# A change to a kernel

A Trainium2 kernel in Tile. Each change is traced through the code before it is run; then its result is given, and at the end why.

## The inputs

From the reference program:

~~~python
D_MODEL = 2048
BATCH = 1
SEQ = 256
DEPTH = 1
CHUNK = 64
GLA_HEADS = 4
GLA_DK = D_MODEL // 2 // GLA_HEADS
GLA_DV = D_MODEL // GLA_HEADS
GLA_RANK = 16
GLA_TAU = 16.0
GMLP_BLOCK = 128
GMLP_GROUPS = 4
GMLP_DG = D_MODEL // GMLP_GROUPS
D_FF = ((8 * D_MODEL + 3 * 256 - 1) // (3 * 256)) * 256
PLE_DIM = 256
ALPHA = (2 * DEPTH) ** 0.25
BETA = (8 * DEPTH) ** -0.25
LN_EPS = 1e-5
SPLIT_SIZES = (
    GLA_HEADS * GLA_DK,
    GLA_HEADS * GLA_DK,
    GLA_HEADS * GLA_DV,
    GLA_HEADS * GLA_DV,
    GLA_HEADS * GLA_RANK,
    D_MODEL,
    D_MODEL,
    D_MODEL,
    D_MODEL,
)
D_IN = sum(SPLIT_SIZES)
kernel_name = "hybrid_gla_gmlp_deepnorm_block"
_first_inputs = setup_inputs
_narrow_inputs = setup_inputs
~~~

The reference program's inputs, by name, type and shape:

~~~text
x: float32 [1, 256, 2048]
p: float32 [1, 1, 256, 256]
ln0_g: float32 [2048]
ln0_b: float32 [2048]
w_in: float32 [1, 2048, 14400]
b_in: float32 [1, 14400]
w_f2: float32 [1, 4, 16, 256]
b_f2: float32 [1, 4, 256]
gla_norm_g: float32 [1, 4, 512]
gmlp_ln_g: float32 [1, 4, 512]
gmlp_ln_b: float32 [1, 4, 512]
w_s: float32 [1, 4, 128, 128]
b_s: float32 [1, 4, 128]
w_o: float32 [1, 2048, 2048]
ln1_g: float32 [1, 2048]
ln1_b: float32 [1, 2048]
w_gu: float32 [1, 2048, 11264]
w_down: float32 [1, 5632, 2048]
w_pg: float32 [1, 2048, 2048]
b_pg: float32 [1, 2048]
w_pu: float32 [1, 256, 2048]
ln2_g: float32 [1, 2048]
ln2_b: float32 [1, 2048]
~~~

## The kernel

This version passes the check below. Parts that the changes do not touch are left out, as marked.

~~~python
from collections import deque
from contextlib import ExitStack
import concourse.bass as bass
import concourse.tile as tile
from concourse import mybir
from concourse.masks import make_identity
from concourse._compat import with_exitstack
F32 = mybir.dt.float32
F32R = mybir.dt.float32r
AF = mybir.ActivationFunctionType
ALU = mybir.AluOpType
P = 128
D = 2048
S = 256
NT = S // P
KT = D // P
CH = 64
NCH = S // CH
H = 4
DK = 256
DV = 512
R = 16
DFF = 5632
# ... lines 24 to 33 stand in the diff
TAU = 16.0
C_Q, C_K, C_V, C_OG, C_FG, C_U, C_Z, C_GA, C_GB = (
    0, 1024, 2048, 4096, 6144, 6208, 8256, 10304, 12352)
@with_exitstack
def block_kernel(ctx: ExitStack, tc: tile.TileContext, x, p, ln0_g, ln0_b, w_in, b_in, w_f2, b_f2,
                 gla_norm_g, gmlp_ln_g, gmlp_ln_b, w_s, b_s, w_o, ln1_g, ln1_b, w_gu, w_down,
                 w_pg, b_pg, w_pu, ln2_g, ln2_b, out):
# ... lines 41 to 43 left out
    p, w_in, b_in, w_f2, b_f2 = p[0, 0], w_in[0], b_in[0], w_f2[0], b_f2[0]
    gla_g = gla_norm_g[0].rearrange("h v -> (h v)")
    gm_g = gmlp_ln_g[0].rearrange("h v -> (h v)")
    gm_b = gmlp_ln_b[0].rearrange("h v -> (h v)")
    w_s, b_s, w_o, w_gu, w_down = w_s[0], b_s[0], w_o[0], w_gu[0], w_down[0]
    w_pg, b_pg, w_pu = w_pg[0], b_pg[0], w_pu[0]
    ln1_g, ln1_b, ln2_g, ln2_b = ln1_g[0], ln1_b[0], ln2_g[0], ln2_b[0]
    const = ctx.enter_context(tc.tile_pool(name="const", bufs=1))
    big = ctx.enter_context(tc.tile_pool(name="big", bufs=NSLOT))
    tmp = ctx.enter_context(tc.tile_pool(name="tmp", bufs=4))
    sm = ctx.enter_context(tc.tile_pool(name="sm", bufs=4))
    pacc = ctx.enter_context(tc.tile_pool(name="pacc", bufs=5, space=bass.MemoryType.PSUM))
    paux = ctx.enter_context(tc.tile_pool(name="paux", bufs=3, space=bass.MemoryType.PSUM))
    def slot(name, dt=F32):
        return big.tile([P, 2048], dt, tag="big", name=name)
    def t2(name):
        return tmp.tile([P, CB], F32, tag="t2", name=name, bufs=NT2)
    def tr(name):
        return tmp.tile([P, CB], F32R, tag="t2", name=name, bufs=NT2)
# ... lines 63 to 66 left out
    class Feat:
        def __init__(self, name, per=8, lo_apart=True):
            self.name, self.per, self.tiles = name, per, {}
        def _tile(self, i):
            if i not in self.tiles:
                if self.per == 8:
                    self.tiles[i] = (slot(f"{self.name}h{i}", F32R), slot(f"{self.name}l{i}", F32R))
                else:
                    b = slot(f"{self.name}{i}", F32R)
                    self.tiles[i] = (b[:, :1024], b[:, 1024:])
            return self.tiles[i]
        def at(self, k, a=0, b=S, n=1):
            o = (k % self.per) * S
            return tuple(x[:, o + a:o + b] for x in self._tile(k // self.per))
        def group(self, k, n):
            o = (k % self.per) * S
            return tuple(x[:, o:o + n * S].rearrange("p (k s) -> p k s", s=S)
                         for x in self._tile(k // self.per))
    rows_t = {}
# ... lines 86 to 95 stand in the diff
            nc.sync.dma_start(xs[t][:, c * XC:(c + 1) * XC],
                              x[t * P:(t + 1) * P, c * XC:(c + 1) * XC])
    ident = const.tile([P, P], F32, name="ident")
    make_identity(nc, ident)
    mhalf = const.tile([P, 4], F32, name="mhalf")
    nc.vector.memset(mhalf, -0.5)
# ... lines 102 to 105 left out
    def load_rows(name, parts):
# ... lines 107 to 110 left out
        for key, src in parts:
            n = src.shape[0] // P
            eng = nc.scalar if name == "rows1" else nc.sync
            eng.dma_start(rows[r0:r0 + n, :], src.rearrange("(t q) -> t q", q=P))
            ROW[key] = (name, r0)
# ... lines 116 to 118 left out
    ROWS2 = [("bqk", b_in[0:2048]), ("bf2", b_f2.rearrange("h d -> (h d)")), ("ln1g", ln1_g),
             ("ln1b", ln1_b), ("bs", b_s.rearrange("g i -> (g i)")), ("bfg", b_in[C_FG:C_FG + P])]
    rows1 = load_rows("rows1", ROWS1)
    def col(key, i, n=P):
        name, r0 = ROW[key]
        return cols[name][:n, r0 + i:r0 + i + 1]
    steps = []
    halves = []
    G = {}
    jobs = deque()
    state = {"load": 0, "split": 0, "use": 0, "raw": 0, "hl": 0}
    limit = {"raw": 3, "hl": 4}
    pair_open = {}
    pending = []
    def flush():
        while pending:
            pending.pop()()
# ... lines 136 to 140 left out
    class Raw:
        def __init__(self):
            self.tile, self.left, self.name = None, 0, f"raw{len(halves)}"
    def add_half(raw, q, src, nk, ncol):
        halves.append((raw, q, src, nk, ncol))
        return len(halves)
    def add_step(split, use, need, free_raw=(), free_hl=None, hl=1):
        steps.append({"split": split, "use": use, "need": need, "free_raw": free_raw, "hl": hl,
                      "free_hl": 0, "out": None})
        i = len(steps) - 1
        if hl and free_hl is None:
            steps[i]["free_hl"] += 1
        return i
    def add_chunk(src, nk, ncol, consume, free_hl=None):
        if pair_open:
            raw, q = pair_open.pop("x"), 1
        else:
            raw, q = Raw(), 0
            pair_open["x"] = raw
        need = add_half(raw, q, src, nk, ncol)
        n = nk * ncol
        def split():
            return cut(raw.tile[:, q * 1024:q * 1024 + n], f"w{need}", n)
        return add_step(split, lambda w: consume(w[:, :n], w[:, 1024:1024 + n]), need,
                        (raw,) if q else (), free_hl)
    def cut(src, name, n=1024):
        w = slot(f"{name}_s", F32R)
        hi, lo = w[:, :n], w[:, 1024:1024 + n]
        if len(src.shape) == 3:
            hi, lo = (x.rearrange("p (a c) -> p a c", a=src.shape[1]) for x in (hi, lo))
        nc.scalar.activation(hi, src, AF.Copy)
        nc.vector.tensor_tensor(out=lo, in0=src, in1=hi.bitcast(F32), op=ALU.subtract)
        return w
    def load_one():
        raw, q, src, nk, ncol = halves[state["load"]]
        if raw.tile is None:
            raw.tile = slot(raw.name)
            state["raw"] += 1
        nc.sync.dma_start(raw.tile[:, q * 1024:q * 1024 + nk * ncol].rearrange(
# ... lines 180 to 184 left out
    def split_one():
        st = steps[state["split"]]
# ... lines 187 to 189 left out
        state["hl"] += st["hl"]
        state["raw"] -= len(st["free_raw"])
        state["split"] += 1
    def split_ready():
        return state["split"] < len(steps) and (
            state["hl"] + steps[state["split"]]["hl"] <= limit["hl"])
    def ahead(nload, nsplit):
        while state["load"] < min(nload, len(halves)):
            load_one()
        while state["split"] < min(nsplit, len(steps)):
            split_one()
    pre = {}
    def before(c, fn):
        pre.setdefault(c, []).append(fn)
    def later(n, fn):
        before(state["use"] + n, fn)
    def consume(c):
        assert c == state["use"] and c < state["split"], (c, state)
        st = steps[c]
        st["use"](st["out"])
        state["hl"] -= st["free_hl"]
        state["use"] = c + 1
    def pump(upto=None):
        end = len(steps) if upto is None else upto
        while state["use"] < end:
# ... lines 215 to 217 left out
            while True:
                if state["split"] <= c or split_ready():
                    if state["split"] < len(steps):
# ... lines 221 to 223 left out
                        continue
# ... lines 225 to 229 left out
    def wcols(w, c0, n=CB):
        return w[:, c0:c0 + n].rearrange("(kt p) c -> p kt c", p=P)
    def mm3(ps, xh, xl, wh, wl, start, stop, **kw):
        nc.tensor.matmul(ps, lhsT=xh, rhs=wh, start=start, stop=False, **kw)
        nc.tensor.matmul(ps, lhsT=xl, rhs=wh, start=False, stop=False, **kw)
        nc.tensor.matmul(ps, lhsT=xh, rhs=wl, start=False, stop=stop, **kw)
    def token_block(src, nk, xT, evac, name, held=None, halves=False):
        flush()
# ... lines 238 to 240 left out
        def one(i, n, t, c0=0, c1=CB, ps=None):
            hi, lo = st["w"][i]
            ps = st["ps"][t] if ps is None else ps
# ... lines 244 to 251 left out
        def mk(i):
            def consume(hi, lo):
                if i == 0:
                    st["ps"] = [acc(f"{name}_{t}") for t in range(NT)]
# ... lines 256 to 259 left out
                if final:
                    if keep:
                        evac(0, st["ps"][0])
                    else:
                        jobs.append(lambda: evac(0, st["ps"][0]))
                if not keep:
                    one(i, size(i), 1)
                elif i == h1_ - 1 and halves:
                    for j in range(2):
# ... lines 269 to 275 stand in the diff
                if final and not halves:
                    jobs.append(lambda: evac(1, st["ps"][1]))
            return consume
        for i in range(nchunk):
            keep = h0_ <= i < h1_
            n = add_chunk(src[:, i * KC:i * KC + size(i), :], size(i), CB, mk(i),
                          keep if keep else None)
            if keep and i == h1_ - 1:
                steps[n]["free_hl"] += h1_ - h0_
    def sums(xT, s, name):
        full = slot(f"{name}_full")
        per = xT.per
        for k in range(0, 2 * s, per):
            n = min(per, 2 * s - k)
            h, l = xT.group(k, n)
            nc.vector.tensor_tensor(out=full[:, k * S:(k + n) * S].rearrange("p (k s) -> p k s", s=S),
                                    in0=h.bitcast(F32), in1=l.bitcast(F32), op=ALU.add)
        v = full[:, :2 * s * S].rearrange("p (k o t m) -> p k o t m", o=2, t=2, m=P)
        a11, a12, a21, a22 = v[:, :, 0, 0], v[:, :, 1, 0], v[:, :, 0, 1], v[:, :, 1, 1]
        n = 4 * s * P
        f = slot(f"{name}_f")
        q = f[:, :n].rearrange("p (i k m) -> p i k m", i=4, m=P)
        nc.vector.scalar_tensor_tensor(out=q[:, 0], in0=a21, scalar=-1.0, in1=a22, op0=ALU.mult,
                                       op1=ALU.subtract)
        nc.vector.scalar_tensor_tensor(out=q[:, 1], in0=q[:, 0], scalar=-1.0, in1=a11, op0=ALU.mult,
                                       op1=ALU.subtract)
        nc.vector.tensor_tensor(out=q[:, 2], in0=a11, in1=a21, op=ALU.subtract)
        nc.vector.tensor_tensor(out=q[:, 3], in0=a12, in1=q[:, 1], op=ALU.subtract)
        if 2 * n <= 2048:
            w = slot(f"{name}_s", F32R)
            hi, lo = w[:, :n], w[:, 1024:1024 + n]
        else:
            hi, lo = slot(f"{name}_sh", F32R)[:, :n], slot(f"{name}_sl", F32R)[:, :n]
        nc.scalar.activation(hi, f[:, :n], AF.Copy)
        nc.vector.tensor_tensor(out=lo, in0=f[:, :n], in1=hi.bitcast(F32), op=ALU.subtract)
        return tuple(x.rearrange("p (i k m) -> p i k m", i=4, m=P) for x in (hi, lo))
    def pair_block(srcs, nk, xT, evacs, name, s, sT):
        npair = nk // 2
        st, B, wb = {}, {}, {}
        left = {"C11": npair, "C21": npair, "C12": npair, "C22": npair - s}
# ... lines 316 to 319 left out
        def mul(key, x, w):
            first = key not in B
            if first:
                B[key] = acc(f"{name}_{key}")
            ps = B[key]
            for j, ((xh, xl), (wh, wl)) in enumerate(zip(x, w)):
                for n, (a, b) in enumerate(((xh, wh), (xl, wh), (xh, wl))):
                    nc.tensor.matmul(ps, lhsT=a, rhs=b, start=first and j == 0 and n == 0,
                                     stop=n == 2, skip_group_check=True)
        def seed(key):
            B[key] = acc(f"{name}_{key}")
            with tc.high_priority(offset=SOON):
                nc.scalar.activation(B[key], B["C12"], AF.Copy)
        def keep(key, nm):
            st[nm] = t2(f"{name}_{nm}")
            with tc.high_priority(offset=SOON):
                nc.scalar.activation(st[nm], B[key], AF.Copy)
# ... lines 337 to 343 left out
        def done(key):
            left[key] -= 1
            if left[key] == 0:
                t, c = int(key[1]) - 1, int(key[2]) - 1
                jobs.append(lambda: evacs[c](t, B[key], st.get({"C21": "v", "C22": "p7"}.get(key))))
        def q(i, j, n=1):
            return raws[i].tile[:, j * CB:(j + n) * CB]
        def sa(i):
            add_half(raws[i], 0, srcs[0][:, 2 * i:2 * i + 2, :], 2, CB)
            need_of[i] = add_half(raws[i], 1, srcs[1][:, 2 * i:2 * i + 2, :], 2, CB)
# ... lines 354 to 392 left out
        def sd(i):
# ... lines 394 to 428 left out
        else:
            todo = [flush] + [f for x in zip(c0, c1) for f in x]
# ... lines 431 to 433 left out
    def soon(n, fn):
        before(len(steps) + n, fn)
    def pairs(w, c0, xT, evac, name, s, sT, bs=(0, 2), vecs=()):
        for b in bs:
            for key, src, o in vecs:
                soon(8, lambda key=key, src=src, o=o, b=b: rowvec(key, src, o, b))
            pair_block((wcols(w, c0 + b * CB), wcols(w, c0 + (b + 1) * CB)), KT, xT,
                       (evac(b), evac(b + 1)), f"{name}{b}", s, sT)
    def rstd_of(var, n, name, eps_scale=None):
        v = sm.tile([P, 4], F32, tag="rs", name=f"{name}_v", bufs=6)
        if eps_scale is None:
            nc.vector.tensor_scalar(out=v[:, :n], in0=var, scalar1=EPS, scalar2=None, op0=ALU.add)
        else:
            nc.vector.tensor_scalar(out=v[:, :n], in0=var, scalar1=eps_scale, scalar2=EPS,
                                    op0=ALU.mult, op1=ALU.add)
        r = sm.tile([P, 4], F32, tag="rs", name=f"{name}_r", bufs=6)
        nc.gpsimd.tensor_tensor(out=r[:, :n], in0=v[:, :n], in1=mhalf[:, :n], op=ALU.pow)
        return r
    def ln_stats_part(stats, j, src):
        nc.vector.bn_stats(out=stats[:, j, :], in_=src)
    def ln_finish(stats, n, name):
        mv = sm.tile([P, 2], F32, tag="mv", name=f"{name}_mv", bufs=6)
        nc.vector.bn_aggr(out=mv, in_=stats[:, :n, :])
        return mv, rstd_of(mv[:, 1:2], 1, name)
    def stats_tile(name):
        return sm.tile([P, 4, 6], F32, tag="st", name=name, bufs=6)
    def transpose4(src, name):
        ps = aux(name)
        for i in range(4):
            nc.tensor.transpose(ps[:, i * P:(i + 1) * P], src[:, i * P:(i + 1) * P], ident)
        return ps
    def split_to(src, xT, k0, t, eng=nc.vector):
        oh, ol = (x[:, :, t * P:(t + 1) * P] for x in xT.group(k0, 4))
        pv = src.rearrange("p (k s) -> p k s", s=P)
        nc.scalar.activation(oh, pv, AF.Copy)
        eng.tensor_tensor(out=ol, in0=pv, in1=oh.bitcast(F32), op=ALU.subtract)
    def affine(eng, out, in_, key, k):
        if eng is nc.scalar:
            nc.scalar.activation(out, in_, AF.Identity, bias=col(key + "b", k), scale=col(key + "g", k))
        else:
            eng.tensor_scalar(out=out, in0=in_, scalar1=col(key + "g", k),
                              scalar2=col(key + "b", k), op0=ALU.mult, op1=ALU.add)
    def turn_gain(ps, key, c, name, eng):
        a = t2(name)
        for i in range(4):
            sl = slice(i * P, (i + 1) * P)
            affine(eng, a[:, sl], ps[:, sl], key, c * 4 + i)
        return a
    def ln_turn(src, xT, t, c, key, name):
        ps = transpose4(src[t][:, c * CB:(c + 1) * CB], f"{name}_ps{t}_{c}")
        a = turn_gain(ps, key, c, f"{name}_{t}_{c}", nc.scalar if c == 3 else nc.vector)
        split_to(a, xT, c * 4, t)
    def pair_ps(src, k0, name):
        ps = aux(f"{name}_ps{k0}")
        for i in range(2):
            for t in range(NT):
                nc.tensor.transpose(ps[:, i * S + t * P:i * S + (t + 1) * P],
                                    src[t][:, (k0 + i) * P:(k0 + i + 1) * P], ident)
        return ps
    def pair_gain(ps, k0, key, name, eng):
        a = t2(f"{name}_{k0}")
        for i in range(2):
            sl = slice(i * S, (i + 1) * S)
            affine(eng, a[:, sl], ps[:, sl], key, k0 + i)
        return a
    def pair_split(a, xT, k0):
        xh, xl = xT.at(k0, 0, 2 * S)
        nc.scalar.activation(xh, a, AF.Copy)
        nc.vector.tensor_tensor(out=xl, in0=a, in1=xh.bitcast(F32), op=ALU.subtract)
    def ln_norm(src, dst, st, name):
        mv, r = ln_finish(st, 4, name)
# ... lines 505 to 511 stand in the diff
            nc.gpsimd.tensor_tensor(out=y, in0=y, in1=bt, op=ALU.add)
    h0 = xs
    h0T = Feat("h0T")
    st0 = [stats_tile(f"st0_{t}") for t in range(NT)]
    def turn_rows(name, rows):
        ps = aux(f"{name}_ps")
# ... lines 518 to 520 left out
        ps = aux(name)
# ... lines 522 to 524 left out
    def wf_job():
        wf = G["wf"] = slot("wf")[:64, :H * DK]
# ... lines 527 to 529 left out
    def ws_job():
        ws = t2("ws")
        nc.sync.dma_start(ws.rearrange("p (g j) -> p g j", g=4), w_s.rearrange("g i j -> i g j"))
        ps = aux("wsT_ps")
        for g in range(4):
            nc.tensor.transpose(ps[:, g * P:(g + 1) * P], ws[:, g * P:(g + 1) * P], ident)
        wt = t2("wsT")
        nc.scalar.activation(wt, ps, AF.Copy)
# ... lines 538 to 555 stand in the diff
    before(14, lambda: turn_rows("rows2", G["rows2"]))
    before(14, wf_job)
    before(26, ws_job)
    def start():
        mv, r, nb = [None] * NT, [None] * NT, [None] * NT
        def stats(t, c0, c1):
            for c in range(c0, c1):
                ln_stats_part(st0[t], c, xs[t][:, c * CB:(c + 1) * CB])
        def norm_dve(t):
            nb[t] = sm.tile([P, 1], F32, tag="nb", name=f"ln0_nb{t}")
            nc.vector.scalar_tensor_tensor(out=nb[t], in0=mv[t][:, 0:1], scalar=-1.0,
                                           in1=r[t][:, 0:1], op0=ALU.mult, op1=ALU.mult)
            nc.vector.tensor_scalar(out=h0[t][:, :1024], in0=h0[t][:, :1024], scalar1=mv[t][:, 0:1],
                                    scalar2=r[t][:, 0:1], op0=ALU.subtract, op1=ALU.mult)
        def norm_act(t):
            for c in (2, 3):
                sl = slice(c * CB, (c + 1) * CB)
                nc.scalar.activation(h0[t][:, sl], h0[t][:, sl], AF.Identity, bias=nb[t],
                                     scale=r[t][:, 0:1])
        def quad(t, c=0):
            return transpose4(h0[t][:, c * CB:(c + 1) * CB], f"h0t_ps{t}_{c}")
# ... lines 577 to 596 left out
        split_to(a0, h0T, 0, 0, nc.gpsimd)
        q1 = quad(1)
        ps = pair_ps(h0, 4, "h0t")
# ... lines 600 to 602 left out
        split_to(a1, h0T, 0, 1, nc.gpsimd)
        pair_split(a, h0T, 4)
        consume(0)
        for c in range(1, 8):
            k0 = 2 * c + 4
            if k0 < KT:
# ... lines 609 to 612 left out
            if k0 < KT:
                a = pair_gain(ps, k0, "ln0", "h0t", nc.vector if c % 2 else nc.scalar)
                ahead(c + 4, c + 2)
                pair_split(a, h0T, k0)
# ... lines 617 to 621 left out
    def fg_consume(i):
        def consume(hi, lo):
# ... lines 624 to 626 left out
            for k in range(8):
                kk = i * 8 + k
                mm3(ps, hi[:, k * P:(k + 1) * P], lo[:, k * P:(k + 1) * P],
                    *h0T.at(kk), kk == 0, kk == KT - 1)
# ... lines 631 to 634 left out
    for i in range(2):
        add_chunk(wcols(w_in, C_FG, P)[:, i * 8:(i + 1) * 8, :], 8, P, fg_consume(i))
    def decay_logits():
        G["qk"] = [slot("qT"), slot("kT")]
        G["dec"] = [slot("dmn"), slot("dlg")]
        mn, lg = G["dec"]
        for i in range(4):
# ... lines 642 to 646 left out
            for j in range(2):
                tl = 2 * i + j
                pj = ps[:, j * S:(j + 1) * S]
                nc.scalar.activation(lg[:, tl * S:(tl + 1) * S], pj, AF.Abs,
                                     bias=col("bf2", tl))
                nc.vector.tensor_scalar(out=mn[:, tl * S:(tl + 1) * S], in0=pj,
                                        scalar1=col("bf2", tl), scalar2=0.0,
                                        op0=ALU.add, op1=ALU.min)
    def decay_log(i):
        lg = G["dec"][1]
        sl = slice((i % 2) * 1024, (i % 2 + 1) * 1024)
        if i < 2:
            nc.scalar.activation(lg[:, sl], lg[:, sl], AF.Exp, scale=-1.0)
        else:
            nc.scalar.activation(lg[:, sl], lg[:, sl], AF.Ln, bias=1.0)
    def decay_scan(tl):
        mn, lg = G["dec"]
        for n in range(NCH):
            a = slice(tl * S + n * CH, tl * S + (n + 1) * CH)
            nc.vector.tensor_tensor_scan(out=mn[:, a], data0=mn[:, a], data1=lg[:, a],
                                         initial=0.0, op0=ALU.add, op1=ALU.subtract)
    def decay_ends():
        cum = G["dec"][0].rearrange("p (t n c) -> p t n c", n=NCH, c=CH)
        be = const.tile([P, 8, NCH], F32, name="be")
        nc.vector.tensor_copy(be, cum[:, :, :, CH - 1])
        es = const.tile([P, 8, NCH, NCH], F32, name="es")
        nc.vector.memset(es, 0.0)
        for m in range(NCH - 1):
            nc.vector.tensor_copy(es[:, :, m, m + 1], be[:, :, m + 1])
# ... lines 676 to 683 stand in the diff
        sl = slice(i * 1024, (i + 1) * 1024)
# ... lines 685 to 691 stand in the diff
            later(n, lambda i=i: decay_log(i))
        for i in range(8):
            later(9 + i, lambda i=i: decay_scan(i))
        later(17, decay_ends)
        for i in range(2):
            later(18 + 2 * i, lambda i=i: decay_exp(i))
    def feat_block(c0, evac, name):
        st = {}
        src = wcols(w_in, c0)
        def mk(i):
            def consume(hi, lo):
                if i == 0:
                    st["ps"] = [pacc.tile([P, CB], F32, tag="acc", name=f"{name}_{t}")
                                for t in range(2)]
                for k in range(KC):
                    kk = i * KC + k
                    for f in range(4):
                        o = k * CB + f * P
                        ps = st["ps"][f // 2][:, (f % 2) * S:(f % 2 + 1) * S]
                        mm3(ps, hi[:, o:o + P], lo[:, o:o + P], *h0T.at(kk),
                            kk == 0 and f % 2 == 0, kk == KT - 1, skip_group_check=True)
                if i == KT // KC - 1:
                    for f in range(2):
                        jobs.append(lambda f=f: evac(f, st["ps"][f]))
            return consume
        for i in range(KT // KC):
            add_chunk(src[:, i * KC:(i + 1) * KC, :], KC, CB, mk(i))
    def q_evac(b):
        def evac(f, ps):
            for j in range(2):
                tl = b * 4 + f * 2 + j
                nc.scalar.activation(G["qk"][0][:, tl * S:(tl + 1) * S], ps[:, j * S:(j + 1) * S],
                                     AF.Identity, bias=col("bqk", tl))
        return evac
    def k_evac(b):
        def evac(f, ps):
            for j in range(2):
                tl = b * 4 + f * 2 + j
                nc.vector.scalar_tensor_tensor(
                    out=G["qk"][1][:, tl * S:(tl + 1) * S], in0=ps[:, j * S:(j + 1) * S],
                    scalar=col("bqk", 8 + tl),
                    in1=G["dec"][1][:, tl * S:(tl + 1) * S], op0=ALU.add, op1=ALU.mult)
            if b == 1 and f == 1:
                for h in range(H):
                    jobs.append(lambda h=h: gla_query(h))
                    jobs.append(lambda h=h: gla_scores(h))
                    jobs.append(lambda h=h: gla_out(h))
        return evac
# ... lines 740 to 743 left out
    def gla_query(h):
        if h == 0:
            G["g3"] = slot("g3")
        u = h % 2
        hs = slice(2 * h, 2 * h + 2)
        g3, es = G["g3"], G["es"]
# ... lines 750 to 753 left out
        for m in (0, 2):
            nc.vector.tensor_tensor(out=kp[:, :, m, :], in0=kT[:, :, m, :],
                                    in1=es[:, hs, m, m + 1].unsqueeze(2).broadcast_to([P, 2, CH]),
                                    op=ALU.mult)
            nc.scalar.activation(kp[:, :, m + 1, :], kT[:, :, m + 1, :], AF.Copy)
        nc.scalar.activation(qs[:, :, 0, :], qT[:, :, 1, :], AF.Copy)
        for n in (2, 3):
            nc.vector.tensor_tensor(out=qs[:, :, n - 1, :], in0=qT[:, :, n, :],
                                    in1=es[:, hs, 1, n].unsqueeze(2).broadcast_to([P, 2, CH]),
                                    op=ALU.mult)
    def gla_scores(h):
# ... lines 765 to 770 left out
        ps = aux(f"sc_ps{h}")
# ... lines 772 to 782 left out
        for r, a, b in ((P, CH, S), (P, S + 3 * CH, 2 * S), (CH, 0, CH),
                        (CH, S + 2 * CH, S + 3 * CH)):
            nc.scalar.activation(sc[:r, a:b], ps[:r, a:b], AF.Copy, scale=DK ** -0.5)
        sh, sl = tr(f"sch{h}"), tr(f"scl{h}")
        nc.scalar.activation(sh, sc, AF.Copy)
        nc.vector.tensor_tensor(out=sl, in0=sc, in1=sh.bitcast(F32), op=ALU.subtract)
        G["sc", h] = tuple(x.rearrange("p (j i) -> p j i", j=2) for x in (sh, sl))
    def gla_out(h):
        if h == 0:
            G["ya"] = [slot(f"ya{t}") for t in range(NT)]
        (sh, sl), (vh, vl), ya = G["sc", h], G["v"], G["ya"]
        gbc = rowvec("glag", gla_g, 0, h)
        hs = slice(h * DV, (h + 1) * DV)
        ss = sm.tile([P, 4], F32, tag="ss", name=f"ss{h}")
        pso = []
        for t in range(NT):
            po = aux(f"o_ps{h}_{t}")
            for j in range(t + 1):
                ts = slice(t * P, (t + 1) * P)
                mm3(po, sh[:, j, ts], sl[:, j, ts], vh[j][:, hs], vl[j][:, hs], j == 0, j == t)
            junk = t2(f"sq{h}_{t}")
# ... lines 804 to 806 left out
        for t in range(NT):
            nc.vector.scalar_tensor_tensor(out=ya[t][:, hs], in0=pso[t], scalar=r[:, t:t + 1],
                                           in1=gbc, op0=ALU.mult, op1=ALU.mult)
    def biased(t, ps, key, src, c0, b, add=None):
        a = t2(f"a_{key}{b}_{t}")
        if add is not None:
            nc.vector.tensor_tensor(out=a, in0=ps, in1=add, op=ALU.add)
            ps = a
        nc.vector.tensor_tensor(out=a, in0=ps, in1=rowvec(f"b_{key}", src, c0, b), op=ALU.add)
        return a
    def og_evac(b):
        def evac(t, ps, add=None):
            a = biased(t, ps, "og", b_in, C_OG, b, add)
            nc.scalar.activation(a, a, AF.Silu)
# ... lines 821 to 828 stand in the diff
    n_act = len(steps) - 2
# ... lines 830 to 835 stand in the diff
                G["yb"] = [slot(f"yb{t}") for t in range(NT)]
            a = biased(t, ps, "z", b_in, C_Z, b, add)
            nc.scalar.activation(a, a, AF.Gelu)
            st = stats_tile(f"zst{b}_{t}")
# ... lines 840 to 849 stand in the diff
                nc.scalar.activation(ah, a, AF.Copy)
                nc.vector.tensor_tensor(out=al, in0=a, in1=ah.bitcast(F32), op=ALU.subtract)
                w.extend((ah, al))
            def mix():
                ah, al = w
                po = aux(f"sg{b}_{t}")
                gs = slice(b * P, (b + 1) * P)
                mm3(po, wsT[0][:, gs], wsT[1][:, gs], ah, al, True, True)
                nc.scalar.activation(G["yb"][t][:, b * CB:(b + 1) * CB], po, AF.Identity,
                                     bias=col("bs", b))
# ... lines 860 to 866 stand in the diff
            nc.scalar.activation(a, a, fn)
# ... lines 868 to 874 stand in the diff
            if "mT" not in G:
                G["mT"] = Feat("mT")
            a = biased(t, ps, "ga", b_in, C_GA, b, add)
            nc.scalar.activation(a, a, AF.Sigmoid)
            cs = slice(b * CB, (b + 1) * CB)
            nc.vector.tensor_tensor(out=a, in0=a, in1=G["ya"][t][:, cs], op=ALU.mult)
            nc.vector.tensor_tensor(out=a, in0=a, in1=G["yb"][t][:, cs], op=ALU.add)
            def tr():
                split_to(transpose4(a, f"mtp{b}_{t}"), G["mT"], b * 4, t)
            jobs.append(tr)
        return evac
    before(len(steps), lambda: limit.update(raw=3, hl=4))
    pairs(w_in, C_GA, h0T, ga_evac, "ga", S_GA, s0, (0,), [("b_ga", b_in, C_GA)])
    soon(2, lambda: rowvec("b_ga", b_in, C_GA, 2))
    for b in range(2, 4):
        token_block(wcols(w_in, C_GA + b * CB), KT, h0T, ga_evac(b), f"ga{b}")
    st1 = [stats_tile(f"st1_{t}") for t in range(NT)]
    def wo_evac(b):
        def evac(t, ps, add=None):
            r = h0[t][:, b * CB:(b + 1) * CB]
            nc.vector.scalar_tensor_tensor(out=r, in0=r, scalar=ALPHA, in1=ps, op0=ALU.mult, op1=ALU.add)
            if add is not None:
                nc.vector.tensor_tensor(out=r, in0=r, in1=add, op=ALU.add)
            ln_stats_part(st1[t], b, r)
# ... lines 899 to 905 stand in the diff
        def __init__(self, x):
            self.x = x
        def at(self, k, a=0, b=S):
            return tuple(x[:, k * S + a:k * S + b] for x in self.x)
    def p_job():
        pT = tr("pT0"), tr("pT1")
# ... lines 912 to 914 left out
        ps = aux("pT_ps")
# ... lines 916 to 920 left out
        nc.vector.tensor_tensor(out=pT[1], in0=ps, in1=pT[0].bitcast(F32), op=ALU.subtract)
    before(len(steps) - 16, p_job)
    def pu_evac(b):
        def evac(t, ps):
            if "pu" not in G:
                G["pu"] = [slot(f"pu{t}") for t in range(NT)]
            nc.scalar.activation(G["pu"][t][:, b * CB:(b + 1) * CB], ps, AF.Copy)
        return evac
    for b in range(4):
        token_block(wcols(w_pu, b * CB), 2, lambda: G["pT"], pu_evac(b), f"pu{b}")
    n_pu = len(steps)
    h1T = {}
    def h1T_get():
        return h1T["x"]
    def turn1(t, c):
        if "x" not in h1T:
            h1T["x"] = Feat("h1T")
        ln_turn(h0, h1T["x"], t, c, "ln1", "h1t")
    for c in range(4):
        before(n_pu - 2 + c // 2, lambda c=c: turn1(0, c))
        before(n_pu + 1 + min(c, 2), lambda c=c: turn1(1, c))
    r1 = h0
    def s1():
        return G["s1"]
    def pg_evac(b):
        def evac(t, ps, add=None):
            cs = slice(b * CB, (b + 1) * CB)
            a = biased(t, ps, "pg", b_pg, 0, b, add)
            nc.scalar.activation(a, a, AF.Sigmoid)
            nc.vector.tensor_tensor(out=a, in0=a, in1=G["pu"][t][:, cs], op=ALU.mult)
            nc.vector.scalar_tensor_tensor(out=r1[t][:, cs], in0=r1[t][:, cs], scalar=ALPHA, in1=a,
                                           op0=ALU.mult, op1=ALU.add)
        return evac
    silu_t = {}
    def gate_evac(j):
        def evac(t, ps, add=None):
            a = t2(f"gt{j}_{t}")
            if add is not None:
                nc.vector.tensor_tensor(out=a, in0=ps, in1=add, op=ALU.add)
                ps = a
            nc.scalar.activation(a, ps, AF.Silu)
            silu_t[(j, t)] = a
        return evac
    def up_evac(j, part, k0):
        def evac(t, ps, add=None):
            if ("act", part) not in G:
                G["act", part] = Feat(f"act{part}_", 4)
            act = G["act", part]
            a = silu_t.pop((j, t))
            if add is not None:
                u = t2(f"up{j}_{t}")
                nc.vector.tensor_tensor(out=u, in0=ps, in1=add, op=ALU.add)
                ps = u
            nc.vector.tensor_tensor(out=a, in0=a, in1=ps, op=ALU.mult)
            def tr():
                split_to(transpose4(a, f"atp{j}_{t}"), act, k0, t)
            jobs.append(tr)
        return evac
    st2 = [sm.tile([P, 8, 6], F32, tag="st8", name=f"st2_{t}", bufs=2) for t in range(NT)]
    def load_gb2():
        G["gb2"] = [slot(f"gb2_{i}") for i in range(2)]
        nc.sync.dma_start(G["gb2"][0], ln2_g.partition_broadcast(P))
        nc.sync.dma_start(G["gb2"][1], ln2_b.partition_broadcast(P))
    def ln2_out(t):
# ... lines 985 to 987 left out
        nb = sm.tile([P, 1], F32, tag="nb", name=f"ln2_nb{t}")
        nc.vector.scalar_tensor_tensor(out=nb, in0=mv[:, 0:1], scalar=-1.0, in1=r[:, 0:1],
                                       op0=ALU.mult, op1=ALU.mult)
        for c in (3, 0, 1, 2):
            sl = slice(c * CB, (c + 1) * CB)
            if c == 3:
                nc.scalar.activation(y[:, sl], y[:, sl], AF.Identity, bias=nb, scale=r[:, 0:1])
                nc.gpsimd.tensor_tensor(out=y[:, sl], in0=y[:, sl], in1=g[:, sl], op=ALU.mult)
                nc.gpsimd.tensor_tensor(out=y[:, sl], in0=y[:, sl], in1=b[:, sl], op=ALU.add)
            else:
                nc.vector.scalar_tensor_tensor(out=y[:, sl], in0=y[:, sl], scalar=mv[:, 0:1],
                                               in1=g[:, sl], op0=ALU.subtract, op1=ALU.mult)
                nc.vector.scalar_tensor_tensor(out=y[:, sl], in0=y[:, sl], scalar=r[:, 0:1],
                                               in1=b[:, sl], op0=ALU.mult, op1=ALU.add)
            if c != 3:
# ... lines 1003 to 1012 stand in the diff
                if b == 3 and c1 == CB:
                    ln2_out(t)
        return evac
# ... lines 1016 to 1042 stand in the diff
        pump(n_act)
    pump()
    run_jobs(100)
_INS = ["x", "p", "ln0_g", "ln0_b", "w_in", "b_in", "w_f2", "b_f2", "gla_norm_g", "gmlp_ln_g",
        "gmlp_ln_b", "w_s", "b_s", "w_o", "ln1_g", "ln1_b", "w_gu", "w_down", "w_pg", "b_pg",
        "w_pu", "ln2_g", "ln2_b"]
_OUTS = [((1, 256, 2048), "float32")]
def kernel(**inputs):
# ... lines 1051 to 1062 left out
    for i, (shape, dtype) in enumerate(_OUTS):
# ... lines 1064 to 1070 left out
~~~

## The check

Each version is built for the chip and then run in the instruction-level simulator with its race detector on. The run must end, and the outputs must be finite and agree with the reference within bounds. A version can fail by a data race, a semaphore race, a deadlock, NaN or inf, wrong values, a read of memory that it has not written, or a refusal by the build. The simulator fills memory that was never written with NaN and refuses most reads of bytes that still belong to an earlier tile. Tile gives a tile its slot at its first write; tiles of one tag take their slots in the order in which the code first writes them, while other ready work may be reordered; a deadlock over slots is found when the kernel is built. The race detector takes semaphore waits and drains, with what follows from them, as order. Queue order serves between TensorE's matmuls and transposes, except in the row-tile case below; on another engine it does not order a compute instruction's write after an earlier compute instruction's read, whatever the distance. It also counts as data races, when nothing orders them, two engines on one PSUM bank and 32-partition quadrant, reads included; two matmuls from different row tiles of one tiling mode into one bank and quadrant; and two Pool instructions in which different Q7 cores both read or both write the same 16 partitions, the cores being counted from each operand's start partition. A wait on an engine's compute instruction covers its earlier compute instructions. Most reads of SBUF or PSUM bytes last written under another tensor's name are refused, padding included.

## Change 1, to the kernel above

~~~diff
--- before.py
+++ after.py
@@ -24,10 +24,10 @@
 CB = 512
 XC = 1024
 KC = 2
-S_IN, S_Z, S_GA, S_PG, S_FF = 2, 0, 2, 2, 3
+S_V, S_IN, S_U0, S_GA, S_WO, S_PG, S_FF, S_DN = 2, 2, 0, 2, 2, 0, 3, 1
 SOON = 150
-NSLOT = 21
-NT2 = 9
+NSLOT = 22
+NT2 = 7
 ET = mybir.EngineType
 ALPHA = 2.0 ** 0.25
 EPS = 1e-5
@@ -86,10 +86,19 @@
     def rowvec(key, src, c0, b):
         k = key, b // 2
         if k not in rows_t:
-            rows_t[k] = tmp.tile([P, 2 * CB], F32, tag="bc", name=f"{key}{b // 2}", bufs=3)
+            rows_t[k] = tmp.tile([P, 2 * CB], F32, tag="bc", name=f"{key}{b // 2}", bufs=2)
             o = c0 + b // 2 * 2 * CB
             nc.sync.dma_start(rows_t[k], src[o:o + 2 * CB].partition_broadcast(P))
         return rows_t[k][:, b % 2 * CB:(b % 2 + 1) * CB]
+    def row2(name, srcs, i, b):
+        k = name, b // 2
+        if k not in rows_t:
+            rows_t[k] = slot(f"{name}r{b // 2}")
+            for j, src in enumerate(srcs):
+                o = b // 2 * 1024
+                nc.sync.dma_start(rows_t[k][:, j * 1024:(j + 1) * 1024],
+                                  src[o:o + 1024].partition_broadcast(P))
+        return rows_t[k][:, i * 1024 + b % 2 * CB:i * 1024 + (b % 2 + 1) * CB]
     xs = [slot(f"xs{t}") for t in range(NT)]
     for t in range(NT):
         for c in range(D // XC):
@@ -269,7 +278,7 @@
                         ps = st["ps"][1] if j == 0 else acc(f"{name}_1b")
                         for ii in range(h0_, h1_):
                             one(ii, size(ii), 1, j * 256, (j + 1) * 256, ps)
-                        evac(1, ps, j)
+                        evac(1, ps, half=j)
                 elif i == h1_ - 1:
                     for ii in range(h0_, h1_):
                         one(ii, size(ii), 1)
@@ -505,7 +514,7 @@
         nc.vector.tensor_scalar(out=dst, in0=src, scalar1=mv[:, 0:1], scalar2=r[:, 0:1],
                                 op0=ALU.subtract, op1=ALU.mult)
     def residual(g, b, c, name):
-        gt, bt = rowvec(f"{name}g", g, 0, c), rowvec(f"{name}b", b, 0, c)
+        gt, bt = (row2(name, (g, b), i, c) for i in range(2))
         for t in range(NT):
             y = h0[t][:, c * CB:(c + 1) * CB]
             nc.gpsimd.tensor_tensor(out=y, in0=y, in1=gt, op=ALU.mult)
@@ -538,18 +547,32 @@
         nc.vector.memset(wt.rearrange("p (g i) -> p g i", g=4)[CH:P, :, 0:CH], 0.0)
         nc.scalar.activation(wsT[0], wt, AF.Copy)
         nc.vector.tensor_tensor(out=wsT[1], in0=wt, in1=wsT[0].bitcast(F32), op=ALU.subtract)
+    def s0():
+        return G["s0"]
     def v_evac(b):
         def evac(t, ps, add=None):
             if "v" not in G:
                 G["v"] = [[slot(f"v{i}_{tt}", F32R) for tt in range(NT)] for i in range(2)]
             a = t2(f"av{b}_{t}")
+            if add is not None:
+                nc.vector.tensor_tensor(out=a, in0=ps, in1=add, op=ALU.add)
+                ps = a
             nc.vector.tensor_tensor(out=a, in0=ps, in1=rowvec("bv", b_in, C_V, b), op=ALU.add)
             vh, vl = (x[t][:, b * CB:(b + 1) * CB] for x in G["v"])
             nc.scalar.activation(vh, a, AF.Copy)
             nc.vector.tensor_tensor(out=vl, in0=a, in1=vh.bitcast(F32), op=ALU.subtract)
         return evac
-    for b in range(4):
+    for b in range(2):
         token_block(wcols(w_in, C_V + b * CB), KT, h0T, v_evac(b), f"v{b}", held=(0, 2) if b == 0 else None)
+    if S_V:
+        before(len(steps) - 4, lambda: G.update(s0=sums(h0T, S_V, "sv")))
+        before(len(steps), lambda: limit.update(raw=4, hl=5))
+        pairs(w_in, C_V, h0T, v_evac, "v", S_V, s0, (2,), [("bv", b_in, C_V)])
+        flush()
+        before(len(steps), lambda: limit.update(raw=3, hl=4))
+    else:
+        for b in range(2, 4):
+            token_block(wcols(w_in, C_V + b * CB), KT, h0T, v_evac(b), f"v{b}")
     for c in range(4):
         before(30 + 5 * c, lambda c=c: residual(ln0_g, ln0_b, c, "ln0"))
     before(10, lambda: G.update(rows2=load_rows("rows2", ROWS2)))
@@ -676,8 +699,8 @@
             for n in range(m + 2, NCH):
                 nc.vector.tensor_tensor(out=es[:, :, m, n], in0=es[:, :, m, n - 1], in1=be[:, :, n],
                                         op=ALU.add)
-        nc.scalar.activation(es, es, AF.Exp, scale=1.0 / TAU)
         G["es"], G["be"] = es, be
+        later(3, lambda: nc.scalar.activation(es, es, AF.Exp, scale=1.0 / TAU))
     def decay_exp(i):
         (mn, lg), be = G["dec"], G["be"]
         n = 4 * NCH
@@ -685,7 +708,7 @@
         bev = be.rearrange("p t n -> p (t n)")[:, i * n:(i + 1) * n].unsqueeze(2).broadcast_to([P, n, CH])
         m = mn[:, sl].rearrange("p (g c) -> p g c", c=CH)
         nc.vector.tensor_tensor(out=m, in0=bev, in1=m, op=ALU.subtract)
-        nc.scalar.activation(lg[:, sl], mn[:, sl], AF.Exp, scale=1.0 / TAU)
+        later(3, lambda: nc.scalar.activation(lg[:, sl], mn[:, sl], AF.Exp, scale=1.0 / TAU))
     def decay_steps():
         later(2, decay_logits)
         for i, n in enumerate((4, 5, 7, 8)):
@@ -821,8 +844,6 @@
             y = G["ya"][t][:, b * CB:(b + 1) * CB]
             nc.vector.tensor_tensor(out=y, in0=y, in1=a, op=ALU.mult)
         return evac
-    def s0():
-        return G["s0"]
     soon(4, lambda: rowvec("b_og", b_in, C_OG, 0))
     for b in range(2):
         token_block(wcols(w_in, C_OG + b * CB), KT, h0T, og_evac(b), f"og{b}")
@@ -830,6 +851,8 @@
     before(len(steps) - 3, lambda: G.update(s0=sums(h0T, S_IN, "s0")))
     before(len(steps), lambda: limit.update(raw=4, hl=5))
     pairs(w_in, C_OG, h0T, og_evac, "og", S_IN, s0, (2,), [("b_og", b_in, C_OG)])
+    def gm_row(i, b):
+        return row2("gm", (gm_g, gm_b), i, b)
     def z_evac(b):
         def evac(t, ps, add=None):
             if b == 0 and t == 0:
@@ -840,10 +863,10 @@
             nc.vector.bn_stats(out=st[:, 0, :], in_=a)
             mv, r = ln_finish(st, 1, f"zln{b}_{t}")
             nc.vector.scalar_tensor_tensor(out=a, in0=a, scalar=mv[:, 0:1],
-                                           in1=rowvec("gmg", gm_g, 0, b), op0=ALU.subtract,
+                                           in1=gm_row(0, b), op0=ALU.subtract,
                                            op1=ALU.mult)
             nc.vector.scalar_tensor_tensor(out=a, in0=a, scalar=r[:, 0:1],
-                                           in1=rowvec("gmb", gm_b, 0, b), op0=ALU.mult, op1=ALU.add)
+                                           in1=gm_row(1, b), op0=ALU.mult, op1=ALU.add)
             w = []
             def parts():
                 ah, al = tr(f"zh{b}_{t}"), tr(f"zl{b}_{t}")
@@ -860,7 +883,10 @@
             later(7, parts)
             later(11, mix)
         return evac
-    pairs(w_in, C_Z, h0T, z_evac, "z", S_Z, s0, (0, 2), [("b_z", b_in, C_Z), ("gmg", gm_g, 0), ("gmb", gm_b, 0)])
+    soon(8, lambda: gm_row(0, 0))
+    pairs(w_in, C_Z, h0T, z_evac, "z", 0, s0, (0,), [("b_z", b_in, C_Z)])
+    soon(8, lambda: gm_row(0, 2))
+    pairs(w_in, C_Z, h0T, z_evac, "z", 0, s0, (2,), [("b_z", b_in, C_Z)])
     def yb_evac(key, c0, b, fn):
         def evac(t, ps, add=None):
             a = biased(t, ps, key, b_in, c0, b, add)
@@ -868,7 +894,9 @@
             y = G["yb"][t][:, b * CB:(b + 1) * CB]
             nc.vector.tensor_tensor(out=y, in0=y, in1=a, op=ALU.mult)
         return evac
-    pairs(w_in, C_U, h0T, lambda b: yb_evac("u", C_U, b, AF.Gelu), "u", S_IN, s0, (0, 2), [("b_u", b_in, C_U)])
+    pairs(w_in, C_U, h0T, lambda b: yb_evac("u", C_U, b, AF.Gelu), "u", S_U0, s0, (0,), [("b_u", b_in, C_U)])
+    pairs(w_in, C_U, h0T, lambda b: yb_evac("u", C_U, b, AF.Gelu), "u", S_IN, s0, (2,),
+          [("b_u", b_in, C_U)])
     pairs(w_in, C_GB, h0T, lambda b: yb_evac("gb", C_GB, b, AF.Sigmoid), "gb", S_IN, s0, (0, 2), [("b_gb", b_in, C_GB)])
     def ga_evac(b):
         def evac(t, ps, add=None):
@@ -899,7 +927,12 @@
             if b == 3:
                 ln_norm(h0[t], h0[t], st1[t], f"ln1_{t}")
         return evac
-    for b in range(4):
+    before(len(steps) - 5, lambda: G.update(sm=sums(G["mT"], S_WO, "sm")))
+    before(len(steps), lambda: limit.update(raw=4, hl=5))
+    pairs(w_o, 0, lambda: G["mT"], wo_evac, "wo", S_WO, lambda: G["sm"], (0,))
+    flush()
+    before(len(steps), lambda: limit.update(raw=3, hl=4))
+    for b in range(2, 4):
         token_block(wcols(w_o, b * CB), KT, lambda: G["mT"], wo_evac(b), f"wo{b}",
                     held=(4, 8) if b == 3 else None)
     class PT:
@@ -1003,10 +1036,12 @@
                 nc.sync.dma_start(out[t * P:(t + 1) * P, sl], y[:, sl])
         nc.sync.dma_start(out[t * P:(t + 1) * P, 3 * CB:], y[:, 3 * CB:])
     def down_evac(b, last):
-        def evac(t, ps, half=None):
+        def evac(t, ps, add=None, half=None):
             c0, c1 = (0, CB) if half is None else (half * 256, (half + 1) * 256)
             r = r1[t][:, b * CB:(b + 1) * CB]
             nc.vector.tensor_tensor(out=r[:, c0:c1], in0=r[:, c0:c1], in1=ps[:, c0:c1], op=ALU.add)
+            if add is not None:
+                nc.vector.tensor_tensor(out=r, in0=r, in1=add, op=ALU.add)
             if last:
                 for c in range(c0, c1, 256):
                     nc.vector.bn_stats(out=st2[t][:, (b * CB + c) // 256, :], in_=r[:, c:c + 256])
@@ -1016,27 +1051,39 @@
     for c in range(4):
         soon(5 + 3 * c, lambda c=c: residual(ln1_g, ln1_b, c, "ln1"))
     soon(3, lambda: rowvec("b_pg", b_pg, 0, 0))
-    for b in range(2):
+    for b in range(4):
+        if b == 2:
+            soon(3, lambda: rowvec("b_pg", b_pg, 0, 2))
         token_block(wcols(w_pg, b * CB), KT, h1T_get, pg_evac(b), f"pg{b}",
                     held=(0, 4) if b == 0 else None)
-    before(len(steps) - 4, lambda: G.update(s1=sums(h1T["x"], S_FF, "s1")))
-    before(len(steps), lambda: limit.update(raw=S_FF + 2, hl=5))
-    pairs(w_pg, 0, h1T_get, pg_evac, "pg", S_PG, s1, (2,), [("b_pg", b_pg, 0)])
+    before(len(steps) - 8, lambda: G.update(s1=sums(h1T["x"], S_FF, "s1")))
     j = 0
     for part, npair in enumerate((3, 3, 3, 2)):
         k_first = j * 4
+        before(len(steps), lambda: limit.update(raw=S_FF + 2, hl=5))
         for i in range(npair):
             pair_block((wcols(w_gu, j * CB), wcols(w_gu, DFF + j * CB)), KT, h1T_get,
                        (gate_evac(j), up_evac(j, part, i * 4)), f"gu{j}", S_FF, s1)
             j += 1
         before(len(steps) + (npair - 1) * 2, lambda: run_jobs(100))
-        for b in range(4):
-            src = w_down[k_first * P:(k_first + npair * 4) * P, b * CB:(b + 1) * CB].rearrange(
-                "(kt p) c -> p kt c", p=P)
+        src = [w_down[k_first * P:(k_first + npair * 4) * P, b * CB:(b + 1) * CB].rearrange(
+            "(kt p) c -> p kt c", p=P) for b in range(4)]
+        act = lambda part=part: G["act", part]
+        if S_DN:
+            before(len(steps) - 6, lambda part=part: G.update(sd=sums(G["act", part], S_DN, f"sd{part}")))
+            before(len(steps), lambda: limit.update(raw=4, hl=5))
+        for b in (0, 2):
+            if S_DN and (part < 3 or b == 0):
+                pair_block(src[b:b + 2], npair * 4, act,
+                           (down_evac(b, part == 3), down_evac(b + 1, part == 3)),
+                           f"dn{part}_{b}", S_DN, lambda: G["sd"])
+        if part < 3 and S_DN:
+            continue
+        for b in range(2 if S_DN else 0, 4):
             last = part == 3 and b == 3
             if last:
                 before(len(steps) - 6, load_gb2)
-            token_block(src, npair * 4, lambda part=part: G["act", part], down_evac(b, part == 3),
+            token_block(src[b], npair * 4, act, down_evac(b, part == 3),
                         f"dn{part}_{b}", held=(0, 4) if last else None, halves=last)
     pump(8)
     with tc.manual_schedule(engines={ET.Activation}):
~~~

### Trace

1. Diff inventory, in order.
- Constants: S_V, S_U0, S_WO and S_DN are new, S_PG is 0. NSLOT 21 to 22, NT2 9 to 7.
- `rowvec` tag "bc": 3 to 2 buffers. New `row2` takes one "big" slot for two vectors.
- `evac(1, ps, half=j)` is now by keyword.
- `residual` uses `row2`.
- `v_evac` takes `add`. v blocks 2 and 3 become a pair block on `sums(h0T, 2, "sv")`.
- Three decay Exp activations move 3 steps later.
- `s0()` moves up. z reads `gm_row` and is split into two calls. u block 0 has s=0.
- wo blocks 0 and 1 become a pair block on `sums(G["mT"], 2, "sm")`.
- `down_evac` takes `add`. All pg blocks are token blocks, and s1 is built 8 steps before their end.
- Down projections become pair blocks with s=1 on G["sd"]. Part 3 keeps token blocks for b=2,3.

2. Space. A big slot is 2048*4 = 8192 bytes, so +8192. A t2 tile is 512*4 = 2048, so two fewer give -4096. A bc tile is 1024*4 = 4096, so one fewer gives -4096. The net is zero bytes per partition.

3. `row2` shapes: j=0 writes columns 0..1023, j=1 writes 1024..2047. A read for b=3, i=1 takes 1024+512..2048. Both halves are written at creation, before any reader. Source offset is `b // 2 * 1024`, the same as `c0 + b // 2 * 2 * CB` with c0=0. The keys ("ln0", 0), ("ln1", 0) and ("gm", 0) do not collide with the "b_..." and "bv" keys.

4. Does every evac called by a pair block accept three arguments? `evacs[c](t, B[key], st.get(...))` passes add third. `v_evac`, `wo_evac` and `pg_evac` have add third, and `down_evac` is now `(t, ps, add=None, half=None)`. The halves path passes `half=j`, so it does not land in add. In `down_evac` the add covers all 512 columns and precedes `bn_stats`. In `v_evac` the sum goes to a, then `in0=ps` reads a. At most one tensor input is in PSUM each time. These operands are legal.

5. `sums` for s=1 on a Feat with per=4: k=0, n=min(4,2)=2, group(0,2) gives two 256-column blocks, n = 4*128 = 512, and 2n=1024 gives one slot. For s=2, n=1024 and 2n=2048, still one slot with hi at 0..1023 and lo at 1024..2047. For s=3, n=1536 and there are two slots. All fit.

6. Are the inputs of each sums written? sv runs at step 16-4=12. `start` fills h0T through k0=2c+4 and consumes steps 0..7, so k 0..3 exist. sm reads mT k 0..3, which come from ga block 0, and two 8-chunk token blocks follow before it. sd reads act k 0..1, from i=0 of that part. Part 3 is tightest: two gate/up blocks, and the hook stands 6 steps before the down pair's first step. The step count and job pace of `pair_block` are in left-out lines. With 8 k-pairs and two weight blocks, there is room for the first block's evacs and transposes. No fault is visible.

7. G["s0"] is assigned twice. The v pair evaluates `s0` while its steps are used. The second assignment is a hook three steps before the end of og token block 1, much later. G["sd"] changes only in the next part's gate/up steps, after its readers. The old tiles stay alive through their readers.

8. Decay. Let f be the step that starts `decay_steps`. The es Exp comes at f+17+3=f+20. The lg Exps come at f+21 and f+23. q takes 16 steps and k block 0 takes 8, so if f is the second fg step, k block 0 ends at f+24, and `k_evac(0)` reads lg after that. `gla_query` is queued by k block 1. Writers still precede readers, and both closures hold local mn, lg, sl and es. Hooks for f+23 run before step f+24 is consumed.

9. Slots in the region under `tc.manual_schedule(engines={ET.Activation})`, where a v pair block now stands and ScalarE keeps code order. At step 12: xs 2, h0T 4, v 4, raw 3, hl 4, and full, f, w 3: 20. During the v pair: 2+4+4, sv 1, wf 1, raw 4, hl 5 = 21, plus ln0 row 1 = 22. That equals NSLOT. After it, with limits 3 and 4: 10, dmn, dlg, qT, ln0 row at most 14, plus 7 = 21. Later GLA use is unchanged and has one slot more.

10. Slots elsewhere. z: h0T 4, xs 2, ya 2, yb 2, s0 1, two gm rows at worst 2, and 9 = 22. gate/up: h0 2, h1T 4, s1 2, act 3, and 10 = 21. Raising the raw limit to 5 while the pending down steps remain: 2+4+2+3+1+10 = 22. The count fits.

11. sm at ga3: h0T 4, mT 4, ya 2, yb 2, xs 2, and 7 = 21, so full fits and f does not at once. Is that a cycle? The hl tiles already split are read by ga3 matmuls into banks already allotted. Those need no new slot and may run ahead of f, which releases slots. The sd case is similar: act 2 gives 20, plus 3 = 23, and ready matmuls free the missing one. Neither is under manual ScalarE order.

12. t2 with 7. z is the worst printed: four a tiles, then `parts` takes two each. After two parts: a3, a4 and four split tiles are 6, ah3 is the seventh, and al3 needs an eighth. It waits for `mix` 1, a matmul whose operands are ready and which needs only an aux bank. Its running frees ah1 and al1. That wait ends. The next block has s=0, so it should add few kept tiles. In gate/up, kept v and p7, two a and one u are 5. Further kept tiles would be in left-out lines.

13. b_og0 and glag0 are live, and glag1 waits for `gla_out(1)`, an earlier job. b_og1 comes 8 steps into the pair, after og block 1's evacs. In z the gm vectors left this tag, so b_z needs only two. The tag suffices.

14. residual ln1: hooks at 5, 8, 11, 14 from the start of pg, while pg evacs of blocks 0..3 come after 8, 16, 24, 32. turn1 reads h0 by n_pu+3, before the first in-place write in code. Tile orders these accesses.

15. Chunk parity: `flush()` stands before the fg chunks and the wo token blocks, so no pending pair work is left across `add_chunk`. The down pair's leftovers flush in the next block.

16. Weighing. No wrong operand, stale name or unwritten read was found. The riskiest new access is the v pair block under ordered ScalarE with 22 of 22 slots. `limit.update(raw=4, hl=5)` with NSLOT = 22 closes it. A slot deadlock from t2 = 7 in unseen pair-block lines remains the main doubt. The forecast is a pass.

Verdict before the run: it passes the check (chance of passing: 70 in 100).

### Result

The version passed the check. It also gave the right result on a Trainium2 chip.

## Why change 1 passed

A near version deadlocked:

~~~text
DeadlockException: Deadlock detected!
Tile ln0b0_822 (needed by I-823, InstDMACopy from kernel.py::91) is waiting for a slot of tag 'bc' of pool 'tmp' (bufs=2); all of that tag's slots are held by bv1_723, ln0g0_820.
If the tiles on a line above must be live at the same time, raise bufs= for their tag or give some of them another tag.
  line 1111, in kernel: with _tile.TileContext(nc) as tc:
~~~

From that version to this one:

~~~diff
--- before.py
+++ after.py
@@ -91,4 +91,13 @@
             nc.sync.dma_start(rows_t[k], src[o:o + 2 * CB].partition_broadcast(P))
         return rows_t[k][:, b % 2 * CB:(b % 2 + 1) * CB]
+    def row2(name, srcs, i, b):
+        k = name, b // 2
+        if k not in rows_t:
+            rows_t[k] = slot(f"{name}r{b // 2}")
+            for j, src in enumerate(srcs):
+                o = b // 2 * 1024
+                nc.sync.dma_start(rows_t[k][:, j * 1024:(j + 1) * 1024],
+                                  src[o:o + 1024].partition_broadcast(P))
+        return rows_t[k][:, i * 1024 + b % 2 * CB:i * 1024 + (b % 2 + 1) * CB]
     xs = [slot(f"xs{t}") for t in range(NT)]
     for t in range(NT):
@@ -506,5 +515,5 @@
                                 op0=ALU.subtract, op1=ALU.mult)
     def residual(g, b, c, name):
-        gt, bt = rowvec(f"{name}g", g, 0, c), rowvec(f"{name}b", b, 0, c)
+        gt, bt = (row2(name, (g, b), i, c) for i in range(2))
         for t in range(NT):
             y = h0[t][:, c * CB:(c + 1) * CB]
@@ -844,12 +853,5 @@
     pairs(w_in, C_OG, h0T, og_evac, "og", S_IN, s0, (2,), [("b_og", b_in, C_OG)])
     def gm_row(i, b):
-        k = "gm", b // 2
-        if k not in G:
-            G[k] = slot(f"gm{b // 2}")
-            for j, src in enumerate((gm_g, gm_b)):
-                o = b // 2 * 1024
-                nc.sync.dma_start(G[k][:, j * 1024:(j + 1) * 1024],
-                                  src[o:o + 1024].partition_broadcast(P))
-        return G[k][:, i * 1024 + b % 2 * CB:i * 1024 + (b % 2 + 1) * CB]
+        return row2("gm", (gm_g, gm_b), i, b)
     def z_evac(b):
         def evac(t, ps, add=None):
~~~

The easiest place to break is `residual` during the v pair block. Here `tag="bc"` has `bufs=2`. `soon(8, ...)` writes `bv1` before the pair block's evacs, and `v_evac` reads it only there. `before(30 + 5 * c, ...)` starts `residual` for c=0. In the near version `residual` called `rowvec` twice and needed `ln0g0` and `ln0b0` together. With `bv1` that makes three live tiles for two slots. The message shows exactly this: `ln0b0_822` waits while `bv1_723` and `ln0g0_820` hold the tag. `ln0g0`'s reader stands after `ln0b0`'s load in code. `bv1`'s last reader likely does too; the message does not name it.

This version calls `row2(name, (g, b), i, c)`. Both vectors sit in one `big` slot and take nothing from `bc`. Counting `big` during the v pair gives 2+4+4, sv 1, wf 1, raw 4, hl 5 and the ln0 row: 22, equal to `NSLOT = 22`. The kernel before the change had `bufs=3` for the same two calls.

The deciding rule is the message's: tiles of one tag that must be live together need as many slots. The written order of first writes is Tile's rule.

The trace in hindsight. The forecast was right. Step 9 came nearest: it counted the ln0 row as one `big` slot and reached 22 of 22 in the v pair block. Step 13 tested the `bc` tag only at og, gla and z. It never set `bv1` beside the ln0 vectors, the one place where the near version failed, so that risk was closed without being named. One detail of step 6 is false: the sm hook, `before(len(steps) - 5, ...)`, stands inside the second ga token block, so 11 of the 16 chunks come before it, not two whole blocks; its conclusion still holds. Steps 6, 8 and 12 lean on left-out lines: the step count of a pair block, where `decay_steps` begins, and the kept t2 tiles. The pass settles that no slot deadlock arises from t2 at 7, `bc` at 2 or `big` at 22. The chip's result was also right.

To carry over. When a tag's `bufs` is cut and a block is rescheduled, list at each hook every tile of that tag still awaiting a reader, including one held by the block in progress, and add all tiles the hook needs at once.
